# A change to a kernel

A Trainium2 kernel in raw Bass. Each change is traced through the code before it is run; then its result is given, and at the end why.

## The inputs

From the reference program:

~~~python
D_MODEL = 1024
BATCH = 1
SEQ = 1024
DEPTH = 2
GRID_W = 64
CTX_LEN = 256
HEAD_DIM = 64
ROPE_THETA = 10000.0
EPS = 1e-6
ATTN_SCALE = HEAD_DIM ** -0.5
Q_BLOCK = 128
ATT_WIDTH = D_MODEL // 2
ATT_HEADS = ATT_WIDTH // HEAD_DIM
ATT_KV_HEADS = ATT_HEADS // 4
ATT_GROUP = ATT_HEADS // ATT_KV_HEADS
ATT_KV_WIDTH = ATT_KV_HEADS * HEAD_DIM
POOL_WINDOWS = (2, 4, 8, 16)
POOL_WIDTH = D_MODEL // 4
POOL_GROUP_DIM = POOL_WIDTH // len(POOL_WINDOWS)
NA_WIDTH = D_MODEL // 4
NA_HEADS = NA_WIDTH // HEAD_DIM
NA_KH_MAX = 8
NA_KW = 16
MIX_WIDTH = ATT_WIDTH + POOL_WIDTH + NA_WIDTH
IN_SPLITS = (ATT_WIDTH, ATT_KV_WIDTH, ATT_KV_WIDTH, ATT_WIDTH,
             POOL_WIDTH, POOL_WIDTH,
             NA_WIDTH, NA_WIDTH, NA_WIDTH, NA_WIDTH)
IN_OFFSETS = tuple(int(o) for o in np.cumsum((0,) + IN_SPLITS))
IN_WIDTH = IN_OFFSETS[-1]
SPLIT_POINTS = IN_OFFSETS[1:-1]
DEPTH_2 = 1
CHUNK = 64
PLE_DIM = 256
FOX_HEADS = 8
FOX_HEAD_DIM = 64
RWKV_HEADS = 8
DECAY_LORA = 64
def setup_inputs(seed=0):
    out = dict(first_inputs(seed))
    for name, value in second_inputs(seed + 1).items():
        if name != "x":
            out[name + "_2"] = value
    return out
def setup_inputs(seed=0):
    import zlib
    import numpy as np
    out = dict(_drawn_inputs(seed))
    spreads = {}
    factors = {'att_q_gain': 8.0,
     'att_k_gain': 8.0,
     'pool_scale': 3.705,
     'na_q_gain': 8.0,
     'na_k_gain': 8.0,
     'na_rpb': 8.0,
     'k_k_2': 3.84,
     'gn_g_2': 4.255,
     'gn_b_2': 22.029,
     'g_ple_2': 200.0,
     'g_ffn_2': 3.304,
     'conv_b_2': 3.218,
     'p_2': 8.0,
     'w_ple_gate_2': 8.0,
     'w_ple_up_2': 8.0}
    for name, (base, spread) in spreads.items():
        noise = np.random.default_rng([zlib.crc32(name.encode()), seed]).standard_normal(out[name].shape)
        drawn = base * np.exp(spread * noise) if base else spread * noise
        out[name] = __import__('jax').numpy.asarray(drawn.astype(out[name].dtype))
    for name, factor in factors.items():
        out[name] = (out[name] * factor).astype(out[name].dtype)
    return out
~~~

## The kernel

This version passes the check below. Parts that the changes do not touch are left out, as marked.

~~~python
from contextlib import ExitStack
import concourse.bass as bass
import numpy as np
from concourse import mybir
ACT = mybir.ActivationFunctionType
ALU = mybir.AluOpType
AX_X = mybir.AxisListType.X
F32 = mybir.dt.float32
F32R = mybir.dt.float32r
P = 128
D = 1024
KD = D // P
SEQ = 1024
CTX = 256
TOK = SEQ + CTX
HD = 64
GRID_W = 64
ROWS = SEQ // GRID_W
DEPTH = 2
BANK = 512
NEG = -1e30
# ... lines 22 to 28 stand in the diff
RPB_ROW = 2 * GRID_W - 1
CHUNK = 64
D_FF = 2816
FF_TILES = D_FF // P
FF_PART = 8
FOX_TILES = 4
C_LOW = 32
R_TILES = 4
R_ALL = 3 * R_TILES + 2
R_HEADS = 2 * R_TILES
N_CHUNKS = SEQ // CHUNK
LEVELS = 6
GN_EPS = 64e-5
DECAY_RATE = float(np.exp(-0.5))
def constants():
    ident = np.eye(P, dtype=np.float32)
# ... lines 45 to 56 left out
    inv = np.zeros((P, 2, TOK), np.float32)
# ... lines 58 to 69 left out
    i, tt = np.arange(P)[:, None], np.arange(P)[None]
    same = (i // CHUNK) == (tt // CHUNK)
    strict = (same & (i < tt)).astype(np.float32)
    incl = (same & (i <= tt)).astype(np.float32)
    levels = []
# ... lines 75 to 79 left out
    heads = FOX_TILES * 2
    minus_row = np.zeros((P, heads * P), np.float32)
    for part in (0, C_LOW):
        minus_row[part:part + heads] = np.kron(-np.eye(heads), np.ones((1, P)))
    pick = np.zeros((P, NORM_TILES, 2 * NORM_TILES), np.float32)
    spread = np.zeros((2 * NORM_TILES, NORM_TILES, P), np.float32)
    for tile in range(NORM_TILES):
        for h in range(2):
            pick[h * HD:(h + 1) * HD, tile, 2 * tile + h] = 1.0 / HD
            spread[2 * tile + h, tile, h * HD:(h + 1) * HD] = 1.0
    running = np.ones((P, SEQ), np.float32)
    running[:, ::CHUNK] = 0.0
    return {
        "c_minus_row": minus_row, "c_running": running, "c_pick": pick, "c_spread": spread,
# ... lines 94 to 100 stand in the diff
        self.eng, self.sem, self.n = eng, sem, 0
    def done(self, ins):
        self.n = self.n + 1
        ins.then_inc(self.sem, 1)
        self.eng.wait_ge(self.sem, self.n)
class Program:
    def __init__(self, nc, ins, out, stack):
        self.nc, self.ins, self.out, self.stack = nc, ins, out, stack
        self.acc = stack.enter_context(nc.psum_tensor("acc", [P, 2, 3 * BANK], F32))
        self.aux = stack.enter_context(nc.psum_tensor("aux", [P, 2, BANK], F32))
        self.names = 0
        self.semaphores = []
    def sbuf(self, st, name, shape, dtype=F32, side="left"):
        self.names += 1
        return st.enter_context(self.nc.sbuf_tensor(f"{name}_{self.names}", shape, dtype, side=side))
    def pair(self, st, name, shape, side="left"):
        return (self.sbuf(st, name + "_hi", shape, F32R, side), self.sbuf(st, name + "_lo", shape, F32R, side))
    def sem(self, name):
        self.names += 1
        self.semaphores.append(self.nc.alloc_semaphore(f"{name}_{self.names}"))
        return self.semaphores[-1]
# ... lines 122 to 125 left out
def weight_tiles(w, col0=0):
    return lambda t: w[bass.ds(t + col0 // P, 1)].rearrange("t p k n -> p (t k) n")
def load(pg, pairs):
    loaded = pg.sem("operands_loaded")
    with pg.nc.Block() as block:
        @block.sync
        def _(sp):
            for dst, src in pairs:
                sp.dma_start(dst, src).then_inc(loaded, 16)
# ... lines 135 to 137 left out
class Weights:
    def __init__(self, pg, st, nk):
# ... lines 140 to 142 left out
        self.loaded = [pg.sem("weights_loaded") for _ in range(2)]
        self.rounded, self.parted = pg.sem("weights_rounded"), pg.sem("weights_parted")
        self.first_rounded = pg.sem("first_weights_rounded")
def stream_weights(sp, tile_of, w, n):
    with sp.Fori(0, n // 2) as i:
        for b in range(2):
            sp.wait_ge(w.parted, 2 * i + b + 1)
            sp.dma_start(w.raw[:, b], tile_of(2 * i + b)).then_inc(w.loaded[b], 16)
def part_first(nc, dve, w):
    dve.sem_inc(w.parted, 2)
# ... lines 153 to 168 left out
def multiply(nc, pe, w, rhs, acc, chunks, nk, acc_ready, acc_free, n, turns=1):
    hi, lo = rhs
    pe.sem_inc(acc_ready, 2)
# ... lines 172 to 184 left out
def flat(ap):
    return ap.rearrange("p a n -> p (a n)")
def gemm_store(pg, w_of, n, rhs, z, chunks, nk=KD, func=None):
    nc = pg.nc
    width = chunks[-1][0] + chunks[-1][1]
    with ExitStack() as st:
        w = Weights(pg, st, nk)
        acc_ready, acc_free = pg.sem("acc_ready"), pg.sem("acc_free")
        with nc.Block() as block:
# ... lines 194 to 206 left out
            def _(act):
                act.sem_inc(acc_free, 2)
# ... lines 209 to 213 left out
def gemm_gate(pg, w_of, n, rhs, y, y0, chunks, func=ACT.Silu):
# ... lines 215 to 219 left out
        acc_ready, acc_free = pg.sem("acc_ready"), pg.sem("acc_free")
# ... lines 221 to 248 left out
def gemm_residual(pg, w_of, n, rhs, x, parts, nk, store=None):
# ... lines 250 to 253 left out
        acc_ready, acc_free, stored = pg.sem("acc_ready"), pg.sem("acc_free"), pg.sem("stored")
# ... lines 255 to 285 left out
def feature_norm(pg, cn, x, h, width, parts):
    nc = pg.nc
    chunks = [c for c in BOTH if c[0] < width]
    with ExitStack() as st:
# ... lines 290 to 298 left out
        with nc.Block() as block:
            @block.scalar
            def _(act):
# ... lines 302 to 308 left out
                for k in range(KD):
                    act.wait_ge(scaled, len(parts) * (k + 1))
                    for c0, cw, a, shift in parts:
                        cols = slice(c0, c0 + cw)
                        nc.scalar.activation(hi[:, k, cols], u[:, k % 2, cols], ACT.Identity,
                                             bias=0.0 if shift is None else shift(k)).then_inc(rounded, 1)
# ... lines 315 to 348 left out
def part_tiles(pg, tiles, dst, loads=()):
# ... lines 350 to 352 left out
    loaded = pg.sem("operands_loaded")
# ... lines 354 to 372 left out
    nc, I = pg.nc, pg.ins
    chunks = [c for c in BOTH if c[0] < width]
    n = len(jobs)
    heads = 2 * n
# ... lines 377 to 383 left out
        loaded, sq_ready, sq_used = pg.sem("operands_loaded"), pg.sem("squares_ready"), pg.sem("squares_used")
        rms_ready, inverted, spread_ready, normed = pg.sem("rms_ready"), pg.sem("inverted"), pg.sem("spread_ready"), pg.sem("normed")
        rot_ready, rot_used, level_ready, done = pg.sem("rot_ready"), pg.sem("rot_used"), pg.sem("level_ready"), pg.sem("done")
# ... lines 387 to 466 left out
    turned, copied = pg.sem("turned"), pg.sem("copied")
# ... lines 468 to 474 left out
                    mm = nc.tensor.transpose(pg.aux[:, g % 2, j * P:(j + 1) * P], tile, cn["ident"][:])
# ... lines 476 to 483 left out
    turned, rounded, parted = pg.sem("turned"), pg.sem("rounded"), pg.sem("parted")
# ... lines 485 to 494 left out
                    mm = nc.tensor.transpose(pg.aux[:, j % 2, i * P:(i + 1) * P], tile, cn["ident"][:])
# ... lines 496 to 510 left out
        self.v_hi, self.v_lo, self.bias = v_hi, v_lo, bias
        self.out_rows, self.sum_rows = (slice(HD, P), slice(0, HD)) if ones_first else (slice(0, HD), slice(HD, P))
def softmax_attention(pg, cn, heads, q_cols, mask=None):
# ... lines 514 to 518 left out
        for q0, qn, tiles in head.blocks:
# ... lines 520 to 527 left out
        count, more, done = first_exp[h + 1] - first_exp[h], len(heads[h + 1].maxima) if h + 1 < n else 0, 0
# ... lines 529 to 544 left out
    with ExitStack() as st:
# ... lines 546 to 551 left out
        cleared, q_rounded, q_parted = pg.sem("cleared"), pg.sem("q_rounded"), pg.sem("q_parted")
        k_rounded, k_parted = pg.sem("k_rounded"), pg.sem("k_parted")
        max_scored, max_done = pg.sem("max_scored"), pg.sem("max_done")
        row_made, row_copied = pg.sem("row_made"), pg.sem("row_copied")
        scored, exp_done, p_parted = pg.sem("scored"), pg.sem("exp_done"), pg.sem("p_parted")
        added, out_copied, inverted = pg.sem("added"), pg.sem("out_copied"), [pg.sem("inverted") for _ in range(2)]
        divided, own = pg.sem("divided"), pg.sem("dve_step")
# ... lines 559 to 567 left out
        with nc.Block() as block:
# ... lines 569 to 636 left out
            def _(act):
                def copy_out(blk):
                    first, last, h, q0, qn = blocks[blk]
# ... lines 640 to 646 left out
                for kind, j, *i in order:
# ... lines 648 to 650 left out
                    elif kind == "exp":
                        h, blk, t, q0, qn, skip, masked = exps[j]
                        bias = heads[h].bias(t) if heads[h].bias else 0.0
# ... lines 654 to 663 left out
            def _(dve):
# ... lines 665 to 690 left out
                def invert(blk, piece):
                    first, last, h, q0, qn = blocks[blk]
# ... lines 693 to 713 left out
            def _(pool):
# ... lines 715 to 722 left out
                def divide(blk):
                    first, last, h, q0, qn = blocks[blk]
# ... lines 725 to 735 left out
def part_keys(pg, k, twice, rest):
    nc = pg.nc
    n = k.shape[0] // HD
    rounded, parted, cleared = pg.sem("rounded"), pg.sem("parted"), pg.sem("cleared")
# ... lines 740 to 758 left out
    done = pg.sem("middles_set")
# ... lines 760 to 771 left out
def attention(pg, cn, units, groups, cols, tiles, span):
# ... lines 773 to 775 left out
    for g, (u0, count, dst) in enumerate(groups):
# ... lines 777 to 780 left out
    with ExitStack() as st:
# ... lines 782 to 789 left out
        turned, turn_copied = pg.sem("turned"), pg.sem("turn_copied")
        out_ready, out_copied, own = pg.sem("out_ready"), pg.sem("out_copied"), pg.sem("dve_step")
        with nc.Block() as block:
            @block.tensor
            def _(pe):
# ... lines 795 to 804 left out
                def turn_group(v, i):
# ... lines 806 to 813 left out
                    mm.then_inc(turned, 1)
                def values(g):
                    u0, count, dst = groups[g]
# ... lines 817 to 838 left out
            def _(dve):
                step = Counter(dve, own)
                def copy_turn(v, i):
# ... lines 842 to 844 left out
                    dve.wait_ge(turned, first_turn[v] + i + 1)
# ... lines 846 to 871 left out
            def _(act):
                for u in range(n + 2):
                    v = u - 2
                    if u < n:
                        width = units[u][1]
                        act.wait_ge(max_ready, u + 1)
                        if v >= 0:
                            act.wait_ge(turned, first_turn[v + 1])
                        nc.scalar.activation(probs[:, u % 2, 0:width], pg.acc[:, u % 2, 0:width], ACT.Exp,
                                             bias=neg_max[:, u % 2:u % 2 + 1],
                                             accum_out=sums[:, u % 2:u % 2 + 1]).then_inc(exp_done, 1)
                    if v >= 0 and slot_of[v] == groups[group_of[v]][1] - 1:
                        g = group_of[v]
                        act.wait_ge(out_ready, g + 1)
                        nc.scalar.copy(groups[g][2], value[0:HD, 0:groups[g][1] * P]).then_inc(out_copied, 1)
            @block.gpsimd
            def _(pool):
                for u in range(n):
                    width = units[u][1]
                    pool.wait_ge(inv_ready, u + 1)
                    nc.gpsimd.tensor_scalar(probs[:, u % 2, 0:width], probs[:, u % 2, 0:width],
                                            inv_sums[:, u % 2:u % 2 + 1], None, ALU.mult).then_inc(probs_ready, 1)
# ... lines 894 to 918 stand in the diff
                    sp.wait_ge(beside, 16 * len(loads))
            @block.scalar
            def _(act):
                act.dma_start(cond[:, 0], I["c"]).then_inc(small, 16)
# ... lines 923 to 954 stand in the diff
def pooling(pg, l, z, out, parts):
    nc, I = pg.nc, pg.ins
    width = TOK if len(parts) == 2 else SEQ
    chunks = BOTH if len(parts) == 2 else MAIN
    with ExitStack() as st:
        inv = pg.sbuf(st, "inv_count", [P, 2, TOK])
# ... lines 961 to 963 left out
        loaded, own, cleared = pg.sem("operands_loaded"), pg.sem("dve_step"), pg.sem("weights_cleared")
        pooled, mixed = pg.sem("pooled"), pg.sem("mixed")
        with nc.Block() as block:
            @block.sync
            def _(sp):
                sp.dma_start(inv[:], I["c_inv"]).then_inc(loaded, 16)
                sp.dma_start(scale[:], I["pool_scale"][l]).then_inc(loaded, 16)
                sp.wait_ge(cleared, 1)
# ... lines 972 to 975 left out
            def _(pool):
                nc.gpsimd.memset(wts[:], 0.0).then_inc(cleared, 1)
            @block.vector
            def _(dve):
# ... lines 980 to 983 left out
                for s0, n in parts:
# ... lines 985 to 987 left out
                    for tile in range(2):
                        src, dst = pad
                        step.done(nc.vector.tensor_copy(src[:, tile, POOL_PAD:POOL_PAD + n], z[:, tile, s0:s0 + n]))
                        for level in range(2 * tile + 2):
# ... lines 992 to 1000 left out
                            src, dst = dst, src
# ... lines 1002 to 1005 left out
                dve.sem_inc(pooled, 1)
# ... lines 1007 to 1019 left out
def na_bias(pg, l, table, inner):
    nc, I = pg.nc, pg.ins
    rpb = I["na_rpb"]
    n = NA_SLOTS * GRID_W
    with ExitStack() as st:
# ... lines 1025 to 1028 left out
        cleared, loaded, own = pg.sem("cleared"), pg.sem("masks_loaded"), pg.sem("dve_step")
        placed = [pg.sem("diagonals_loaded") for _ in range(2)]
        flipped, masked = pg.sem("flipped"), pg.sem("masked")
        with nc.Block() as block:
            @block.sync
            def _(sp):
                sp.dma_start(mask[:], I["c_colmask"]).then_inc(loaded, 16)
                sp.dma_start(flip[:], I["c_flip"]).then_inc(loaded, 16)
                sp.wait_ge(cleared, 1)
                for h in range(NA_HEADS):
                    if h >= 2:
                        sp.wait_ge(flipped, h - 1)
                    for a in range(2):
                        first = (l * NA_HEADS + h) * 15 * RPB_ROW
                        src = bass.AP(rpb.tensor, first, [[1, GRID_W], [RPB_ROW, 15], [1, GRID_W]])
                        sp.dma_start(diag[a * 64:a * 64 + 64, h % 2, a:a + 15, :], src).then_inc(placed[h % 2], 16)
            @block.tensor
            def _(pe):
                pe.wait_ge(loaded, 32)
                for h in range(NA_HEADS):
                    pe.wait_ge(placed[h % 2], 32 * (h // 2 + 1))
# ... lines 1050 to 1056 left out
            def _(dve):
                step = Counter(dve, own)
                nc.vector.memset(diag[:], 0.0).then_inc(cleared, 1)
                dve.wait_ge(loaded, 32)
                step.done(nc.vector.tensor_scalar(fill[:], mask[:], -1.0, -NEG, ALU.add, ALU.mult))
                for h in range(NA_HEADS):
                    dve.wait_ge(flipped, h + 1)
                    across = lambda m: m[:].unsqueeze(1).to_broadcast([P, NA_SLOTS, GRID_W])
                    nc.vector.tensor_tensor(table[:, h], pg.acc[:, h % 2, 0:n].rearrange("p (a n) -> p a n", n=GRID_W),
                                            across(mask), ALU.mult).then_inc(masked, 1)
# ... lines 1067 to 1072 left out
def first_block(pg, cn, x_dram):
    nc, I = pg.nc, pg.ins
    with ExitStack() as both:
# ... lines 1076 to 1078 left out
        def norm_in(l, xT, loads):
            mod = mods[l]
# ... lines 1081 to 1087 left out
        for l in range(DEPTH):
            last = l == DEPTH - 1
            with ExitStack() as end:
# ... lines 1091 to 1094 left out
                mod = mods[l]
# ... lines 1096 to 1102 left out
def mixers(pg, cn, l, feats, st):
    nc, I = pg.nc, pg.ins
# ... lines 1105 to 1140 left out
        softmax_attention(pg, cn, [query_head(h) for h in range(8)], SEQ + q_ctx * P)
# ... lines 1142 to 1151 left out
    with ExitStack() as na:
# ... lines 1153 to 1167 left out
        units, groups = [], []
# ... lines 1169 to 1200 left out
        acc_ready, acc_free = pg.sem("acc_ready"), pg.sem("acc_free")
# ... lines 1202 to 1241 left out
        acc_ready, acc_free = pg.sem("acc_ready"), pg.sem("acc_free")
        raw_used, diff_ready, cleared = pg.sem("raw_used"), pg.sem("diff_ready"), pg.sem("cleared")
# ... lines 1244 to 1281 left out
        acc_ready, acc_free = pg.sem("acc_ready"), pg.sem("acc_free")
# ... lines 1283 to 1316 left out
        acc_ready, acc_free = pg.sem("acc_ready"), pg.sem("acc_free")
# ... lines 1318 to 1365 left out
def forget_sums(pg, cn, h, c_parts, minus_c):
    nc, I = pg.nc, pg.ins
    n = FOX_TILES * 2
    with ExitStack() as st:
# ... lines 1370 to 1372 left out
        bias = pg.sbuf(st, "b_f", [n, 1])
        logit, mag, soft, ones, c_sum = (pg.sbuf(st, k, [n, SEQ]) for k in ("logit", "magnitude", "softplus", "ones", "c_sum"))
        summed, c_rounded, turned = pg.sem("summed"), pg.sem("c_rounded"), pg.sem("turned")
        loaded, made, act_step, own = pg.sem("operands_loaded"), pg.sem("logits_made"), pg.sem("act_step"), pg.sem("dve_step")
# ... lines 1377 to 1392 left out
                    mm = nc.tensor.transpose(pg.aux[:, 0, t * n:(t + 1) * n], c_sum[:, t * P:(t + 1) * P], cn["ident"][0:n, 0:n])
# ... lines 1394 to 1423 left out
def forgetting_attention(pg, cn, h, yT):
    nc, I = pg.nc, pg.ins
    n_heads, n_tiles = FOX_TILES * 2, SEQ // P
    with ExitStack() as st:
# ... lines 1428 to 1443 left out
        with ExitStack() as prep:
            gains = pg.sbuf(prep, "gains", [P, 2])
            rows, masks = pg.sbuf(prep, "minus_row", [P, n_heads * P]), pg.sbuf(prep, "causal", [P, 2, P])
# ... lines 1447 to 1453 left out
        def forgetting_head(i):
# ... lines 1455 to 1466 left out
            return Head(q[lo:lo + HD, i // 2, :], maxima, blocks, yT[:, i // 2, :], k[:, i // 2, :], lambda t: beside_middle(v_hi, t, i),
                        lambda t: beside_middle(v_lo, t, i), k=k[lo:lo + HD, i // 2, :],
                        bias=lambda t: minus_c[:, t, i:i + 1], ones_first=i % 2 == 1)
        softmax_attention(pg, cn, [forgetting_head(i) for i in range(n_heads)], SEQ, mask=causal[:, 1, :])
def round_operands(pg, pairs):
    done = pg.sem("rounded")
# ... lines 1473 to 1478 left out
def rwkv_prepare(pg, cn, z, cols, a_in, b_in, bonus, end_decay):
    nc, I = pg.nc, pg.ins
    with ExitStack() as st:
        lora = pg.sbuf(st, "lora", [P, R_TILES * P])
        running = pg.sbuf(st, "running", [P, SEQ])
        sig, total, before, inv, cur, prev, rate, kk, sq = (
            pg.sbuf(st, k, [P, SEQ]) for k in ("sig", "total", "before", "inv_decay", "decay", "prev_decay", "rate", "kk", "sq"))
        loaded, turned = pg.sem("operands_loaded"), pg.sem("tanh_done")
# ... lines 1487 to 1489 left out
        own = pg.sem("dve_step")
        with nc.Block() as block:
# ... lines 1492 to 1497 left out
            def _(act):
                low = z[0:HD, 3 * R_TILES, :]
                nc.scalar.activation(low, low, ACT.Tanh).then_inc(turned, 1)
                gate = z[:, 3 * R_TILES + 1, :]
                nc.scalar.activation(gate, gate, ACT.Sigmoid).then_inc(turned, 1)
                for p in range(R_TILES):
# ... lines 1504 to 1506 left out
                    nc.scalar.activation(sig[:], pg.acc[:, 0, 0:SEQ], ACT.Sigmoid, bias=cols["w0_2"][:, p:p + 1]).then_inc(sig_ready, 1)
                    nc.scalar.activation(rate[:], pg.acc[:, 1, 0:SEQ], ACT.Sigmoid, bias=cols["a0_2"][:, p:p + 1]).then_inc(rate_ready, 1)
# ... lines 1509 to 1512 left out
                    nc.scalar.activation(inv[:], total[:], ACT.Exp, scale=DECAY_RATE).then_inc(decay_ready, 1)
                    nc.scalar.activation(prev[:], before[:], ACT.Exp, scale=-DECAY_RATE).then_inc(decay_ready, 1)
                    act.wait_ge(ksum_ready, p + 1)
                    nc.scalar.activation(sq[:], flat(pg.aux[:]), ACT.Sqrt, scale=float(HD)).then_inc(krms_ready, 1)
            @block.tensor
            def _(pe):
                pe.wait_ge(loaded, 48)
                pe.wait_ge(turned, 2)
                for p in range(R_TILES):
                    for part, lo, used in ((0, 0, sig_ready), (1, HD, rate_ready)):
                        if p >= 1:
                            pe.wait_ge(used, p)
# ... lines 1525 to 1540 left out
            def _(dve):
                step = Counter(dve, own)
                tt, stt = nc.vector.tensor_tensor, nc.vector.scalar_tensor_tensor
                dve.wait_ge(loaded, 48)
                for p in range(R_TILES):
# ... lines 1546 to 1549 left out
                    nc.vector.tensor_tensor_scan(total[:], running[:], sig[:], 0.0, ALU.mult, ALU.add).then_inc(total_ready, 1)
                    dve.wait_ge(total_ready, 2 * p + 1)
                    tt(before[:], total[:], sig[:], ALU.subtract).then_inc(total_ready, 1)
# ... lines 1553 to 1570 left out
                    stt(bonus[:, p, :], flat(pg.aux[:]), float(HD), v, ALU.mult, ALU.mult).then_inc(tile_done, 1)
                dve.wait_ge(tile_done, R_TILES)
def rwkv_scan(pg, cn, z, a_in, b_in, end_decay):
    nc, I = pg.nc, pg.ins
    H, n_tiles = R_HEADS, SEQ // P
    AB, AK, RB, RK, TURN_BK, TURN_V, FIRST = range(7)
    inner_steps = [AB, AK, RB, RK, TURN_BK, TURN_V, FIRST]
    for j in range(1, LEVELS):
        inner_steps += [("g", j)] + ([("t", j)] if j < LEVELS - 1 else []) + [("tt", j)]
    Q = len(inner_steps)
    at = {s: i for i, s in enumerate(inner_steps)}
# ... lines 1582 to 1584 left out
    for t in range(n_tiles):
        if t + 1 < n_tiles:
            done = 0
            for i, s in enumerate(inner_steps):
                order.append((t + 1, s, None))
                while done < len(outer_steps) and (done + 1) * Q <= (i + 1) * len(outer_steps):
                    order.append((t, None, outer_steps[done]))
                    done += 1
        else:
            order += [(t, None, s) for s in outer_steps]
    with ExitStack() as st:
        masks = {k: pg.sbuf(st, k, [P, P]) for k in ("strict", "incl")}
# ... lines 1597 to 1617 stand in the diff
        def slot(h):
            return h % 2 * (H // 2) + h // 2
        r_of = lambda h, t: head(z[:, 0:R_TILES, :], h, t)
        k_of = lambda h, t: head(z[:, R_TILES:2 * R_TILES, :], h, t)
        a_of = lambda h, t: head(a_in, h, t)
        b_of = lambda h, t: head(b_in, h, t)
        with nc.Block() as block:
            @block.sync
            def _(sp):
# ... lines 1627 to 1637 stand in the diff
                        lhs, rhs = {AB: (b_of, a_of), AK: (k_of, a_of), RB: (b_of, r_of), RK: (k_of, r_of)}[s]
                        for h in range(H):
                            mm = nc.tensor.matmul(heads[:, slot(h)], lhs(h, t), rhs(h, t), start=True, stop=True)
                    elif s == TURN_BK:
                        for i, src in enumerate((b_in, z[:, R_TILES:2 * R_TILES, :])):
                            for p in range(R_TILES):
                                c0 = i * BANK + p * P
                                mm = nc.tensor.transpose(dst[:, c0:c0 + P], src[:, p, t * P:(t + 1) * P], cn["ident"][:])
                    elif s == TURN_V:
                        for p in range(R_TILES):
                            mm = nc.tensor.transpose(dst[:, p * P:(p + 1) * P], z[:, 2 * R_TILES + p, t * P:(t + 1) * P], cn["ident"][:])
# ... lines 1649 to 1655 stand in the diff
                            pe.wait_ge(level_ready, t * LEVELS + j + 1)
                            pe.wait_ge(used, t * Q + (at[FIRST] if j == 1 else at["t", j - 1]) + 1)
                        else:
# ... lines 1659 to 1671 stand in the diff
                    rows, cols = slice(ci * CHUNK, (ci + 1) * CHUNK), slice(ci * CHUNK, (ci + 1) * CHUNK)
                    pair = lambda ap, p: ap[:, p, n * CHUNK:(n + 1) * CHUNK]
                    mine = lambda h: slice(h * CHUNK, (h + 1) * CHUNK)
                    value = lambda h: tok[rows, b, 2, h * HD:(h + 1) * HD]
                    if s == 0:
                        pe.wait_ge(state_ready, n + 1)
                        pe.wait_ge(used, t * Q + at[TURN_V] + 1)
# ... lines 1679 to 1687 left out
                    elif s == 1:
# ... lines 1689 to 1693 left out
                        for h in range(H):
                            nc.tensor.matmul(ps_y[:, mine(h)], value(h), rk_t[rows, b, slot(h), cols],
                                             start=False, stop=False, skip_group_check=True)
                        for p in range(R_TILES):
                            nc.tensor.matmul(ps_s[:, p * P:(p + 1) * P], tok[rows, b, 1, p * P:(p + 1) * P],
                                             tok[rows, b, 2, p * P:(p + 1) * P], start=(p == 0), stop=False, skip_group_check=True)
                    elif s == 2:
                        pe.wait_ge(x_copied, n + 1)
                        pe.wait_ge(used, (t + 1) * Q)
# ... lines 1703 to 1709 stand in the diff
                        for p in range(R_TILES):
                            mm = nc.tensor.matmul(ps_s[:, p * P:(p + 1) * P], tok[rows, b, 0, p * P:(p + 1) * P],
                                                  u_sb[rows, p * P:(p + 1) * P], start=False, stop=True, skip_group_check=True)
                        mm.then_inc(sum_ready, 1)
                        for h in range(H):
                            mm = nc.tensor.matmul(ps_y[:, mine(h)], u_sb[rows, mine(h)], rb_t[rows, b, slot(h), cols],
                                                  start=False, stop=True, skip_group_check=True)
                        mm.then_inc(y_ready, 1)
                for t, s_in, s_out in order:
                    if s_in is not None:
                        inner(t, s_in)
                    else:
                        outer(t, *s_out)
            @block.vector
            def _(dve):
                step = Counter(dve, own)
# ... lines 1726 to 1735 stand in the diff
                    elif s in (AK, RB, RK):
                        if t >= 2 and s == AK:
                            dve.wait_ge(y_ready, 2 * (t - 1))
                        dst, m = {AK: (ak_t, "strict"), RB: (rb_t, "incl"), RK: (rk_t, "incl")}[s]
                        op = tt(dst[:, b], heads, across(masks[m][:]), ALU.mult)
                    elif s == TURN_BK:
                        op = nc.vector.tensor_copy(tok[:, b, 0:2, :], src.rearrange("p (a n) -> p a n", a=2))
# ... lines 1743 to 1755 stand in the diff
                    if s == 3:
                        dve.wait_ge(sum_ready, n + 1)
                        if n >= 1:
                            dve.wait_ge(state_ready, n + 1)
                        sums = ps_s.rearrange("p (a n) -> p a n", a=R_TILES)
                        step.done(tt(state[0:HD, :, 0:HD], state[0:HD, :, 0:HD], sums[0:HD, :, 0:HD], ALU.add))
                        step.done(tt(state[HD:P, :, HD:P], state[HD:P, :, HD:P], sums[HD:P, :, HD:P], ALU.add))
                        tt(state[:], state[:], end_decay[:, :, n:n + 1].to_broadcast([P, R_TILES, P]), ALU.mult).then_inc(state_ready, 1)
                for t, s_in, s_out in order:
                    if s_in is not None:
                        inner(t, s_in)
                    else:
# ... lines 1768 to 1775 stand in the diff
                    if s == 0:
                        act.wait_ge(x_ready, n + 1)
                        nc.scalar.copy(x_sb[rows, :], ps_x).then_inc(x_copied, 1)
                    elif s == 2:
                        act.wait_ge(u_ready, n + 1)
                        nc.scalar.copy(u_sb[rows, :], ps_u).then_inc(u_copied, 1)
                    elif s == 3:
                        act.wait_ge(y_ready, n + 1)
                        tokens = slice(n * CHUNK, (n + 1) * CHUNK)
                        heads = ps_y.rearrange("p (a b n) -> p a b n", b=2, n=CHUNK)
                        for odd in range(2):
# ... lines 1787 to 1793 stand in the diff
                    if n >= 2:
                        pool.wait_ge(made, (n - 2) // LEVELS * Q + at["g", (n - 2) % LEVELS] + 1)
                    nc.gpsimd.tensor_tensor(level_t[:, n % 2], ab_t[:], across(levels[:, j, :]), ALU.mult).then_inc(level_ready, 1)
                for t in range(n_tiles):
# ... lines 1798 to 1806 stand in the diff
def rwkv_finish(pg, cn, z, cols, y, bonus):
    nc, I = pg.nc, pg.ins
    with ExitStack() as st:
        w = pg.sbuf(st, "w_gate_up", [P, R_TILES * P])
        sq, rstd = pg.sbuf(st, "sq", [P, SEQ]), pg.sbuf(st, "rstd", [P, SEQ])
        eps = pg.sbuf(st, "gn_eps", [P, 1])
        loaded, eps_made = pg.sem("operands_loaded"), pg.sem("eps_made")
        gate_ready, mean_ready, centred, sq_ready = pg.sem("gate_ready"), pg.sem("mean_ready"), pg.sem("centred"), pg.sem("sq_ready")
        var_ready, std_ready, done, own = pg.sem("var_ready"), pg.sem("std_ready"), pg.sem("tile_done"), pg.sem("dve_step")
        with nc.Block() as block:
# ... lines 1817 to 1839 left out
            def _(act):
                act.wait_ge(eps_made, 1)
                for p in range(R_TILES):
# ... lines 1843 to 1847 left out
                    nc.scalar.activation(rstd[:], pg.acc[:, 1, 0:SEQ], ACT.Sqrt, bias=eps[:]).then_inc(std_ready, 1)
            @block.vector
            def _(dve):
                step = Counter(dve, own)
                tt, stt = nc.vector.tensor_tensor, nc.vector.scalar_tensor_tensor
                nc.vector.memset(eps[:], GN_EPS).then_inc(eps_made, 1)
                for p in range(R_TILES):
                    col = lambda name: cols[name][:, p:p + 1]
                    dve.wait_ge(mean_ready, p + 1)
                    tt(y[:, p, :], y[:, p, :], pg.acc[:, 0, 0:SEQ], ALU.subtract).then_inc(centred, 1)
# ... lines 1858 to 1862 left out
                    tt(bonus[:, p, :], bonus[:, p, :], flat(pg.aux[:]), ALU.mult).then_inc(done, 1)
                dve.wait_ge(done, R_TILES)
def feed_forward_up(pg, h, conv, conv_b, t0, n, g):
    nc, I = pg.nc, pg.ins
    w_up = I["w_up_2"]
    hi, lo = g
    with ExitStack() as st:
# ... lines 1870 to 1872 left out
        acc_ready, raw_ready, raw_used = pg.sem("acc_ready"), pg.sem("raw_ready"), pg.sem("raw_used")
        cleared, conv_done, gelu_done = pg.sem("cleared"), pg.sem("conv_done"), pg.sem("gelu_done")
        gated, rounded, g_parted = pg.sem("gated"), pg.sem("rounded"), pg.sem("g_parted")
        with nc.Block() as block:
            @block.sync
            def _(sp):
                with sp.Fori(0, n) as i:
                    for b in range(2):
                        sp.wait_ge(w.parted, 2 * i + b + 1)
                        sp.dma_start(w.raw[:, b], weight_tiles(w_up, (t0 + b * FF_TILES) * P)(i)).then_inc(w.loaded[b], 16)
# ... lines 1883 to 1889 left out
            def _(act):
                act.sem_inc(raw_ready, 2)
                with act.Fori(0, n) as i:
                    for b in range(2):
                        act.wait_ge(acc_ready, 2 * i + b + 3)
                        act.wait_ge(raw_used, 2 * i + b + 1)
                        nc.scalar.copy(raw[:, b, 2:], pg.acc[:, b, 0:SEQ]).then_inc(raw_ready, 1)
# ... lines 1897 to 1900 left out
                    nc.scalar.copy(flat(hi[:, bass.ds(i, 1), :]), u[:, 0]).then_inc(rounded, 1)
            @block.vector
            def _(dve):
                part_first(nc, dve, w)
                stt = nc.vector.scalar_tensor_tensor
                for b in range(2):
                    nc.vector.memset(raw[:, b, 0:2], 0.0).then_inc(cleared, 1)
                dve.wait_ge(cleared, 2)
                dve.sem_inc(raw_used, 2)
                dve.sem_inc(g_parted, 1)
                with dve.Fori(0, n) as i:
                    for b in range(2):
# ... lines 1913 to 1916 left out
                        nc.vector.tensor_scalar(u[:, b], raw[:, b, 0:SEQ], col(conv[0]), col(conv_b), ALU.mult, ALU.add).then_inc(conv_done, 1)
# ... lines 1918 to 1931 left out
    nc, I = pg.nc, pg.ins
# ... lines 1933 to 1935 left out
        cols = {k: pg.sbuf(st, k, list(I[k].shape)) for k in names}
# ... lines 1937 to 1994 left out
def build(nc, ins, out):
    with ExitStack() as stack:
        pg = Program(nc, ins, out, stack)
        cn = {k: pg.sbuf(stack, k, [P, P]) for k in ("ident", "head_mean", "rot", "mean")}
        cn["eps"] = pg.sbuf(stack, "eps", [P, 1])
        pg.ones = pg.sbuf(stack, "ones", [P, 1])
        cn["ident_r"] = pg.sbuf(stack, "ident_rounded", [P, P], F32R)
        made = pg.sem("constants_made")
        loaded = pg.sem("constants_loaded")
# ... lines 2004 to 2074 left out
~~~

## The check

Each version is built for the chip and then run in the instruction-level simulator with its race detector on. The run must end, and the outputs must be finite and agree with the reference within bounds. A version can fail by a data race, a semaphore race, a deadlock, NaN or inf, wrong values, a read of memory that it has not written, or a refusal by the build. The simulator fills memory that was never written with NaN and refuses most reads of bytes that still belong to an earlier tile.

## Change 1, to the kernel above

~~~diff
--- before.py
+++ after.py
@@ -22,7 +22,6 @@
 EPS = 1e-6
 ATTN_SCALE = HD ** -0.5
 POOL_PAD = 8
-MOD_SLOTS = 6
 NORM_TILES = 8
 NA_HEADS = 4
 NA_SLOTS = 16
@@ -94,7 +93,7 @@
         "c_ident": ident, "c_head_mean": head_mean, "c_rot": rot, "c_flip": np.kron(np.eye(2), np.eye(GRID_W)[::-1]).astype(np.float32),
         "c_cos": np.cos(ang).astype(np.float32), "c_sin": np.sin(ang).astype(np.float32),
         "c_inv": inv, "c_colmask": col, "c_causal": np.stack([causal, causal.T], 1),
-        "c_strict": strict, "c_incl": incl, "c_levels": np.stack(levels, 1),
+        "c_strict": strict, "c_incl": incl, "c_same": np.concatenate([np.eye(CHUNK, dtype=np.float32)] * 2, 0), "c_levels": np.stack(levels, 1),
     }
 class Counter:
     def __init__(self, eng, sem):
@@ -894,25 +893,28 @@
 def modulation(pg, cn, l, mod, gain_x, gain_c, loads):
     nc, I = pg.nc, pg.ins
     n = 3 * KD
+    wide = BANK // P
+    groups = n // wide
     with ExitStack() as st:
-        slots = pg.sbuf(st, "weights", [P, MOD_SLOTS, KD, P])
+        slots = pg.sbuf(st, "weights", [P, 2, wide, KD, P])
         cond = pg.sbuf(st, "cond", [P, 2, KD])
         act_c = pg.sbuf(st, "act_c", [P, KD, 2])
+        rows = pg.sbuf(st, "rows", [2, n * P])
         bias = pg.sbuf(st, "bias", [P, n])
         gain = pg.sbuf(st, "gain", [P, KD])
-        loaded = [pg.sem("weights_loaded") for _ in range(MOD_SLOTS)]
-        small, acc_ready, acc_free = pg.sem("small_loaded"), pg.sem("acc_ready"), pg.sem("acc_free")
-        cond_ready, own, beside = pg.sem("cond_ready"), pg.sem("dve_step"), pg.sem("operands_loaded")
+        loaded = [pg.sem("weights_loaded") for _ in range(2)]
+        small, acc_ready, copied = pg.sem("small_loaded"), pg.sem("acc_ready"), pg.sem("row_copied")
+        cond_ready, turned, beside, own = pg.sem("cond_ready"), pg.sem("turned"), pg.sem("operands_loaded"), pg.sem("dve_step")
         with nc.Block() as block:
-            def stream(queue, first):
-                tile_of = weight_tiles(I["w_mod"][l])
-                with queue.Fori(0, n // MOD_SLOTS) as i:
-                    for b in range(first, MOD_SLOTS, 2):
-                        queue.wait_ge(acc_ready, MOD_SLOTS * i + b + 1)
-                        queue.dma_start(slots[:, b], tile_of(MOD_SLOTS * i + b)).then_inc(loaded[b], 16)
+            def fetch(queue, g):
+                if g >= 2:
+                    queue.wait_ge(acc_ready, g - 1)
+                tiles = I["w_mod"][l, g * wide:(g + 1) * wide].rearrange("t p k n -> p t k n")
+                queue.dma_start(slots[:, g % 2], tiles).then_inc(loaded[g % 2], 16)
             @block.sync
             def _(sp):
-                stream(sp, 0)
+                for g in range(0, groups, 2):
+                    fetch(sp, g)
                 for dst, src in loads:
                     sp.dma_start(dst, src).then_inc(beside, 16)
                 if loads:
@@ -923,32 +925,36 @@
                 act.dma_start(cond[:, 1], I["c_ctx"]).then_inc(small, 16)
                 act.dma_start(bias[:], I["b_mod"][l]).then_inc(small, 16)
                 act.dma_start(gain[:], I["norm_gain"][l]).then_inc(small, 16)
+                fetch(act, 1)
                 act.wait_ge(small, 64)
                 nc.scalar.activation(act_c[:].rearrange("p k s -> p s k"), cond[:], ACT.Silu).then_inc(cond_ready, 1)
-                stream(act, 1)
+                for g in range(groups):
+                    act.wait_ge(acc_ready, g + 1)
+                    nc.scalar.copy(rows[:, g * BANK:(g + 1) * BANK], pg.acc[0:2, g % 2, 0:BANK]).then_inc(copied, 1)
+                    if g % 2 == 1 and g + 2 < groups:
+                        fetch(act, g + 2)
             @block.tensor
             def _(pe):
                 pe.wait_ge(cond_ready, 1)
-                pe.sem_inc(acc_ready, MOD_SLOTS)
-                with pe.Fori(0, n // MOD_SLOTS) as i:
-                    for b in range(MOD_SLOTS):
-                        pe.wait_ge(loaded[b], 16 * i + 16)
-                        pe.wait_ge(acc_free, MOD_SLOTS * i + b + 1)
-                        for k in range(KD):
-                            mm = nc.tensor.matmul(pg.acc[:, b % 2, 0:2], slots[:, b, k, :], act_c[:, k, :],
-                                                  start=(k == 0), stop=(k == KD - 1))
-                        mm.then_inc(acc_ready, 1)
+                for g in range(groups):
+                    pe.wait_ge(loaded[g % 2], 16 * (g // 2 + 1))
+                    if g >= 2:
+                        pe.wait_ge(copied, g - 1)
+                    for k in range(KD):
+                        mm = nc.tensor.matmul(pg.acc[0:2, g % 2, 0:BANK], act_c[:, k, :], slots[:, g % 2, :, k, :],
+                                              start=(k == 0), stop=(k == KD - 1))
+                    mm.then_inc(acc_ready, 1)
+                pe.wait_ge(copied, groups)
+                for m in range(n):
+                    mm = nc.tensor.transpose(pg.aux[:, 0, 2 * m:2 * m + 2], rows[:, m * P:(m + 1) * P], cn["ident"][0:2, 0:2])
+                mm.then_inc(turned, 1)
             @block.vector
             def _(dve):
                 step = Counter(dve, own)
                 dve.wait_ge(small, 64)
-                dve.sem_inc(acc_free, 2)
-                with dve.Fori(0, n // 2) as i:
-                    for b in range(2):
-                        dve.wait_ge(acc_ready, 2 * i + b + MOD_SLOTS + 1)
-                        nc.vector.tensor_scalar(flat(mod[:, bass.ds(2 * i + b, 1), :]), pg.acc[:, b, 0:2],
-                                                bias[:, bass.ds(2 * i + b, 1)], None, ALU.add).then_inc(acc_free, 1)
-                dve.wait_ge(acc_free, n + 2)
+                dve.wait_ge(turned, 1)
+                step.done(nc.vector.tensor_tensor(mod[:], pg.aux[:, 0, 0:2 * n].rearrange("p (m s) -> p m s", s=2),
+                                                  bias[:].unsqueeze(2).to_broadcast([P, n, 2]), ALU.add))
                 for s, g in ((0, gain_x), (1, gain_c)):
                     step.done(nc.vector.tensor_scalar(g[:], mod[:, KD:2 * KD, s], 1.0, None, ALU.add))
                     step.done(nc.vector.tensor_tensor(g[:], g[:], gain[:], ALU.mult))
@@ -1597,21 +1603,26 @@
         levels = pg.sbuf(st, "levels", [P, LEVELS, P])
         ab_t = pg.sbuf(st, "ab_t", [P, H, P])
         level_t = pg.sbuf(st, "level_t", [P, 2, H, P])
-        inv = pg.sbuf(st, "inverse", [P, H, P])
-        inv_t = pg.sbuf(st, "inverse_t", [P, 2, H, P])
-        g_sb = pg.sbuf(st, "g", [P, H, P])
+        same = pg.sbuf(st, "same", [P, CHUNK])
+        inv = pg.sbuf(st, "inverse", [P, H, CHUNK])
+        inv_t = pg.sbuf(st, "inverse_t", [P, 2, H, CHUNK])
+        g_sb = pg.sbuf(st, "g", [P, H, CHUNK])
+        inv_t_diag, g_diag = pg.sbuf(st, "inverse_t_diagonal", [P, H, P]), pg.sbuf(st, "g_diagonal", [P, H, P])
         ak_t, rb_t, rk_t = (pg.sbuf(st, k, [P, 2, H, P]) for k in ("ak_t", "rb_t", "rk_t"))
         tok = pg.sbuf(st, "token_major", [P, 2, 3, R_TILES * P])
         x_sb, u_sb = pg.sbuf(st, "x", [P, H * CHUNK]), pg.sbuf(st, "u", [P, H * CHUNK])
         state = pg.sbuf(st, "state", [P, R_TILES, P])
         region = [pg.acc[:, b, 0:SEQ] for b in range(2)]
         by_head = [r.rearrange("p (h n) -> p h n", h=H) for r in region]
+        below = [r[:, 0:H * CHUNK].rearrange("p (h n) -> p h n", h=H) for r in region]
+        chunk_rows = [slice(c * CHUNK, (c + 1) * CHUNK) for c in range(2)]
         ps_x, ps_u = pg.aux[0:CHUNK, 0, :], pg.aux[0:CHUNK, 1, :]
         ps_s, ps_y = pg.acc[:, 0, SEQ:SEQ + BANK], pg.acc[0:CHUNK, 1, SEQ:SEQ + BANK]
         loaded, made, used = pg.sem("masks_loaded"), pg.sem("inner_made"), pg.sem("inner_used")
         level_ready, start_ready, pool_step = pg.sem("level_ready"), pg.sem("inverse_started"), pg.sem("pool_step")
         x_ready, x_copied, u_ready, u_copied = pg.sem("x_ready"), pg.sem("x_copied"), pg.sem("u_ready"), pg.sem("u_copied")
         sum_ready, state_ready, y_ready, y_copied = pg.sem("sum_ready"), pg.sem("state_ready"), pg.sem("y_ready"), pg.sem("y_copied")
+        g_placed, start_placed, inv_placed, cleared = pg.sem("g_placed"), pg.sem("start_placed"), pg.sem("inverse_placed"), pg.sem("cleared")
         own = pg.sem("dve_step")
         def head(ap, h, t):
             return ap[h % 2 * HD:(h % 2 + 1) * HD, h // 2, t * P:(t + 1) * P]
@@ -1627,11 +1638,12 @@
                 sp.dma_start(masks["strict"][:], I["c_strict"]).then_inc(loaded, 16)
                 sp.dma_start(masks["incl"][:], I["c_incl"]).then_inc(loaded, 16)
                 sp.dma_start(levels[:], I["c_levels"]).then_inc(loaded, 16)
+                sp.dma_start(same[:], I["c_same"]).then_inc(loaded, 16)
             @block.tensor
             def _(pe):
                 def inner(t, s):
                     q = t * Q + at[s]
-                    dst, heads = region[q % 2], by_head[q % 2]
+                    dst, heads, out = region[q % 2], by_head[q % 2], below[q % 2]
                     if q >= 2:
                         pe.wait_ge(used, q - 1)
                     if s in (AB, AK, RB, RK):
@@ -1649,7 +1661,7 @@
                     elif s == FIRST:
                         pe.wait_ge(level_ready, t * LEVELS + 1)
                         for h in range(H):
-                            mm = nc.tensor.matmul(heads[:, h], level_t[:, t * LEVELS % 2, h, :], cn["ident"][:], start=True, stop=True)
+                            mm = nc.tensor.matmul(out[:, h], level_t[:, t * LEVELS % 2, h, :], same[:], start=True, stop=True)
                     else:
                         kind, j = s
                         if kind == "g":
@@ -1659,13 +1671,18 @@
                             pe.wait_ge(used, t * Q + at["g", j] + 1)
                             if j == 1:
                                 pe.wait_ge(start_ready, t + 1)
+                                pe.wait_ge(start_placed, 2 * (t + 1))
                             else:
                                 pe.wait_ge(used, t * Q + at["tt", j - 1] + 1)
+                            if kind == "tt":
+                                pe.wait_ge(g_placed, 2 * (t * (LEVELS - 1) + j))
+                            elif j >= 2:
+                                pe.wait_ge(inv_placed, 2 * (t * (LEVELS - 3) + j - 1))
                         for h in range(H):
                             lhs, rhs = {"g": (level_t[:, (t * LEVELS + j) % 2, h, :], inv[:, h, :]),
-                                        "t": (inv_t[:, t % 2, h, :], g_sb[:, h, :]),
-                                        "tt": (g_sb[:, h, :], inv_t[:, t % 2, h, :])}[kind]
-                            mm = nc.tensor.matmul(heads[:, h], lhs, rhs, start=True, stop=True)
+                                        "t": (inv_t_diag[:, h, :], g_sb[:, h, :]),
+                                        "tt": (g_diag[:, h, :], inv_t[:, t % 2, h, :])}[kind]
+                            mm = nc.tensor.matmul(out[:, h], lhs, rhs, start=True, stop=True)
                     mm.then_inc(made, 1)
                 def outer(t, ci, s):
                     n, b = 2 * t + ci, t % 2
@@ -1703,7 +1720,7 @@
                         if n >= 1:
                             pe.wait_ge(u_copied, n)
                         for h in range(H):
-                            mm = nc.tensor.matmul(ps_u[:, mine(h)], inv_t[rows, b, slot(h), cols], x_sb[rows, mine(h)], start=True, stop=True)
+                            mm = nc.tensor.matmul(ps_u[:, mine(h)], inv_t[rows, b, slot(h), :], x_sb[rows, mine(h)], start=True, stop=True)
                         mm.then_inc(u_ready, 1)
                     else:
                         pe.wait_ge(u_copied, n + 1)
@@ -1726,10 +1743,11 @@
                 tt = nc.vector.tensor_tensor
                 across = lambda m: m.unsqueeze(1).to_broadcast([P, H, P])
                 nc.vector.memset(state[:], 0.0).then_inc(state_ready, 1)
-                dve.wait_ge(loaded, 48)
+                nc.vector.memset(g_diag[:], 0.0).then_inc(cleared, 1)
+                dve.wait_ge(loaded, 64)
                 def inner(t, s):
                     q, b = t * Q + at[s], t % 2
-                    src, heads = region[q % 2], by_head[q % 2]
+                    src, heads, out = region[q % 2], by_head[q % 2], below[q % 2]
                     dve.wait_ge(made, q + 1)
                     if s == AB:
                         op = tt(ab_t[:], heads, across(masks["strict"][:]), ALU.mult)
@@ -1743,13 +1761,15 @@
                     elif s == TURN_V:
                         op = nc.vector.tensor_copy(tok[:, b, 2, :], src[:, 0:BANK])
                     elif s == FIRST:
-                        op = tt(inv[:], heads, across(cn["ident"][:]), ALU.add)
+                        op = tt(inv[:], out, same[:].unsqueeze(1).to_broadcast([P, H, CHUNK]), ALU.add)
                     elif s[0] == "g":
-                        op = nc.vector.tensor_copy(g_sb[:], heads)
+                        if t * (LEVELS - 1) + s[1] >= 2:
+                            dve.wait_ge(g_placed, 2 * (t * (LEVELS - 1) + s[1] - 1))
+                        op = nc.vector.tensor_copy(g_sb[:], out)
                     elif s[0] == "t":
-                        op = tt(inv[:], inv[:], heads, ALU.add)
+                        op = tt(inv[:], inv[:], out, ALU.add)
                     else:
-                        op = tt(inv_t[:, b], inv_t[:, b], heads, ALU.add)
+                        op = tt(inv_t[:, b], inv_t[:, b], out, ALU.add)
                     op.then_inc(used, 1)
                 def outer(t, ci, s):
                     n = 2 * t + ci
@@ -1768,8 +1788,26 @@
                         outer(t, *s_out)
             @block.scalar
             def _(act):
+                def place(dst, src, placed):
+                    for c, rows in enumerate(chunk_rows):
+                        nc.scalar.copy(dst[rows, :, rows], src[rows]).then_inc(placed, 1)
+                act.wait_ge(cleared, 1)
                 for t, s_in, s_out in order:
                     if s_out is None:
+                        if s_in == FIRST:
+                            act.wait_ge(start_ready, t + 1)
+                            if t >= 2:
+                                act.wait_ge(y_ready, 2 * (t - 1))
+                            for rows in chunk_rows:
+                                nc.scalar.copy(inv_t[rows, t % 2], inv_t_diag[rows, :, rows]).then_inc(start_placed, 1)
+                        elif isinstance(s_in, tuple) and s_in[0] == "g":
+                            act.wait_ge(used, t * Q + at[s_in] + 1)
+                            if t * (LEVELS - 1) + s_in[1] >= 2:
+                                act.wait_ge(made, t * Q + at[s_in])
+                            place(g_diag, g_sb, g_placed)
+                        elif isinstance(s_in, tuple) and s_in[0] == "tt" and s_in[1] < LEVELS - 2:
+                            act.wait_ge(used, t * Q + at[s_in] + 1)
+                            place(inv_t_diag, inv_t[:, t % 2], inv_placed)
                         continue
                     ci, s = s_out
                     n, rows = 2 * t + ci, slice(ci * CHUNK, (ci + 1) * CHUNK)
@@ -1787,7 +1825,7 @@
                             nc.scalar.copy(a_in[odd * HD:(odd + 1) * HD, :, tokens], heads[:, :, odd, :]).then_inc(y_copied, 1)
             @block.gpsimd
             def _(pool):
-                pool.wait_ge(loaded, 48)
+                pool.wait_ge(loaded, 64)
                 across = lambda m: m.unsqueeze(1).to_broadcast([P, H, P])
                 def level(t, j):
                     n = t * LEVELS + j
@@ -1798,9 +1836,10 @@
                     pool.wait_ge(used, t * Q + at[AB] + 1)
                     level(t, 0)
                     pool.wait_ge(level_ready, t * LEVELS + 1)
-                    if t >= 2:
-                        pool.wait_ge(y_ready, 2 * (t - 1))
-                    nc.gpsimd.tensor_tensor(inv_t[:, t % 2], level_t[:, t * LEVELS % 2], across(cn["ident"][:]), ALU.add).then_inc(start_ready, 1)
+                    if t >= 1:
+                        pool.wait_ge(made, (t - 1) * Q + at["t", LEVELS - 2] + 1)
+                    first = level_t[:, t * LEVELS % 2]
+                    nc.gpsimd.tensor_tensor(inv_t_diag[:], first, across(cn["ident"][:]), ALU.add).then_inc(start_ready, 1)
                     pool.wait_ge(start_ready, t + 1)
                     for j in range(1, LEVELS):
                         level(t, j)
~~~

### Trace

1. The hunks, in the diff's order.
 - `MOD_SLOTS` goes, and the constant `c_same` ([128, 64], two stacked 64-identities) arrives.
 - `modulation`: `slots` becomes [P,2,4,8,128], `rows` [2,3072] is new. Matmuls write `acc[0:2, g%2, 0:512]`, and transposes write `aux[:,0,0:48]`. Semaphores are `loaded[2]`, `acc_ready`, `copied`, `turned`.
 - `rwkv_scan` buffers: `inv`, `inv_t`, `g_sb` shrink to 64 columns. `same`, `inv_t_diag`, `g_diag` and four semaphores are new.
 - PE: new `out` views, operands and waits. DVE: compact evacuations and a `g_placed` wait. ACT: placement copies. Pool: start goes into `inv_t_diag`.

2. Modulation weight flow. n=24, wide=4, groups=6. SP fetches g=0, then 2 after `acc_ready`>=1, then 4 after >=3. ACT fetches 1, then 3 after copying g=1, then 5 after copying g=3. PE waits `loaded[g%2]` at 16, 16, 32, 32, 48, 48. Could two DMAs share one count? Fetch 2 is issued only when `acc_ready`>=1, which needs matmul group 0, which needed `loaded[0]`>=16 already full. Fetch 5 needs `acc_ready`>=4, so group 3 has consumed slot 1. At most one DMA per semaphore is in flight, and no slot is overwritten early.

3. Modulation PSUM. Group g writes the first bank of `acc[:, g%2]`, 512 fp32 = 2 KiB, one whole bank. ACT copies after `acc_ready`>=g+1; PE at g=2 waits `copied`>=1, at g=5 `copied`>=4. PE and ACT are therefore on different banks. Each chain has `start` at k=0 only, and one open group per bank. The rhs `slots[:, g%2, :, k, :]` is [128,4,128], steps 1024 and 1, 512 moving elements; the output lists them flat as 512. Element counts and order agree (t, then n), so row column 512g+128t+n is output feature (4g+t)*128+n. Whether the builder wants equal rank is not shown; the counts match.

4. Transposes. PE waits `copied`>=6, so all 3072 columns of `rows` are written. Each takes [2,128] with `ident[0:2,0:2]` into two columns: [128,2] at 2m. In fp32 the 24 flags clear bits only, not data. DVE waits `turned`>=1, set by the last transpose, and matmuls complete in program order. Adding `bias` broadcast over s gives `mod[P,24,2]`, the layout the old `flat(mod[:, ds, :])` had. `step.done` waits before the gains read `mod`. `cn["ident"]` must be loaded by then; that load lies in left-out lines of `build`.

5. Deadlock in modulation? ACT issues fetch 1 before its first wait, and its fetch 3 follows copy 1, when `acc_ready`>=2 already holds. PE at g=3 needs `copied`>=2 and fetch 3; both come from ACT without a PE step beyond g=1. No cycle. Space: slots grow 8 KiB and `rows` takes 12 KiB; the total cannot be formed from the printed lines.

6. Scan algebra. Q=21: AB0, AK1, RB2, RK3, BK4, V5, FIRST6, g1=7, t1=8, tt1=9, ..., g4=16, t4=17, tt4=18, g5=19, tt5=20. With block-diagonal levels, `level_t.T @ same` yields the block's 64 columns per row, and `inv = out + same`. g is `level_t.T @ inv`, compact. t needs a block-diagonal lhsT, supplied by `inv_t_diag`. tt uses `g_diag.T @ inv_t`. Are the off-diagonal blocks zero? `g_diag` is memset by DVE and ACT waits `cleared`; `inv_t_diag` is rewritten whole by Pool each tile as level plus identity. The u matmul takes all 64 compact columns in place of `cols`.

7. `same` before its first read. Four DMAs increment `loaded` to 64; DVE and Pool wait 64. PE FIRST waits `level_ready`, which Pool signals after its wait for 64. Closed.

8. g placement. DVE at g_j writes `g_sb` after `g_placed`>=2(5t+j-1): t=0, j=2 waits 2; t=1, j=1 waits 10; t=7, j=5 waits 78. ACT makes two increments per g, so these are exactly all earlier placements. ACT overwrites `g_diag` after `made`>=21t+at[g]: for g2 that is step 9, tt1, its last reader. For g1 of t=1 the count 28 covers tt5 of tile 0. PE tt_j waits 2(5t+j), the current placement. Every side of this buffer is ordered.

9. `inv_t_diag` and `inv_t`. ACT places after tt1, tt2, tt3 (j<4): six increments per tile. PE t2 of tile 0 waits 2, t4 waits 6, t2 of tile 1 waits 8; they match. ACT writes after `used` of tt_j, later than t_j's read. Does DVE tt_{j+1} overwrite `inv_t` under ACT's read? PE t_{j+1} waits `inv_placed` before tt_{j+1} runs, for j up to 3. After tt4 there is no placement, and no t5 exists to need it.

10. Start. Pool for t>=1 waits `made`>=(t-1)21+18, the end of t4, the last reader of the old `inv_t_diag`; t4 itself waited for the last placement, so ACT's writes are behind too. ACT then copies the diagonal blocks into `inv_t[rows, t%2]` after `start_ready`>=t+1 and, for t>=2, `y_ready`>=2(t-1). At t=2 that is 2, both chunks of tile 0, whose u matmuls precede y on PE. The `y_ready` wait removed from Pool has moved here with the writer. PE t1 and tt1 wait `start_placed`>=2(t+1), so ACT's copy precedes DVE's first update as well.

11. Can ACT now stall the lockstep? It walks the same `order`. At FIRST it needs Pool's start, hence `used` of AB in the same tile, earlier in the order. At g it needs `used` of that g, where DVE needs only an earlier placement. At tt likewise. PE t_j waits only on ACT items at earlier positions. The `y_ready` wait concerns outer steps of t-2, which precede inner(t). No cycle appears. Pool's `made` wait is already implied by `used` of AB.

12. Banks. `below` is the first 512 columns of each region, one bank; eight closed groups of [128,64] do not accumulate across heads. PE at q still waits `used`>=q-1, and ACT's new copies touch only SBUF. Partition starts 0 and 64 on ACT are ordinary quadrant starts. Scan space changes by +256 bytes: 8 KiB removed, 8 KiB plus 256 added.

13. Weighing. No printed line leaves an access unordered, a count unreachable or a value displaced. The riskiest new access is ACT's read of `inv_t` into `inv_t_diag` beside DVE's next update, closed by `pe.wait_ge(inv_placed, 2 * (t * (LEVELS - 3) + j - 1))`. Residual doubt rests on modulation's 20 KiB growth and the three-dimensional rhs. The forecast is a pass.

Verdict before the run: it passes the check (chance of passing: 83 in 100).

### Result

The version passed the check.

## Why change 1 passed

A near version failed with a data race:

~~~text
PsumBankConflict: PSUM bank conflict (core 0): Activation READ(acc) and the earlier DVE READ(acc) both use PSUM bank 3, partitions 0-31, and nothing orders them: the earlier instruction is DVE instruction #1380 and engine Activation is only synchronized with DVE instructions through #1379.
Prior Instruction I-22474 : DVE TensorCopy wait:S[inner_made_694]>=8 out=[dt.float32@g_683_set:[[512, 128], [1, 512]]] in=[dt.float32@acc_set+1536:[[3072, 128], [1, 512]]]  update:S[inner_used_695]++1
[cut]
~~~

From that version to this one:

~~~diff
--- before.py
+++ after.py
@@ -1647,7 +1647,4 @@
                     if q >= 2:
                         pe.wait_ge(used, q - 1)
-                        before = inner_steps[(q - 2) % Q]
-                        if isinstance(before, tuple) and before[0] == "g":
-                            pe.wait_ge(g_placed, 2 * ((q - 2) // Q * (LEVELS - 1) + before[1]))
                     if s in (AB, AK, RB, RK):
                         lhs, rhs = {AB: (b_of, a_of), AK: (k_of, a_of), RB: (b_of, r_of), RK: (k_of, r_of)}[s]
@@ -1767,4 +1764,6 @@
                         op = tt(inv[:], out, same[:].unsqueeze(1).to_broadcast([P, H, CHUNK]), ALU.add)
                     elif s[0] == "g":
+                        if t * (LEVELS - 1) + s[1] >= 2:
+                            dve.wait_ge(g_placed, 2 * (t * (LEVELS - 1) + s[1] - 1))
                         op = nc.vector.tensor_copy(g_sb[:], out)
                     elif s[0] == "t":
@@ -1803,6 +1802,8 @@
                                 nc.scalar.copy(inv_t[rows, t % 2], inv_t_diag[rows, :, rows]).then_inc(start_placed, 1)
                         elif isinstance(s_in, tuple) and s_in[0] == "g":
-                            act.wait_ge(made, t * Q + at[s_in] + 1)
-                            place(g_diag, below[(t * Q + at[s_in]) % 2], g_placed)
+                            act.wait_ge(used, t * Q + at[s_in] + 1)
+                            if t * (LEVELS - 1) + s_in[1] >= 2:
+                                act.wait_ge(made, t * Q + at[s_in])
+                            place(g_diag, g_sb, g_placed)
                         elif isinstance(s_in, tuple) and s_in[0] == "tt" and s_in[1] < LEVELS - 2:
                             act.wait_ge(used, t * Q + at[s_in] + 1)
~~~

The near version broke at the `g` step. The PSUM result of that step is needed twice: compact in `g_sb` and block-diagonal in `g_diag`.

In the near version ACT ran `place(g_diag, below[(t * Q + at[s_in]) % 2], g_placed)` after `made`, the same signal that released DVE's copy. The message shows that pair: a DVE copy waiting `inner_made` >= 8 and reading `acc_set+1536`. That is step 7 of tile 0, `g` at level 1; region 1 starts at column 1536, bank 3. ACT read the same bank and nothing ordered the two. The deciding rule comes from the message, and the Trainium skill's PSUM page agrees: ScalarE and VectorE may not access one bank and quadrant together, two reads included.

In this version ACT waits `used` at `t * Q + at[s_in] + 1` and reads `g_sb` in SBUF, so the PSUM bank has one reader. The old PE wait on `g_placed` protected the bank from the next write while ACT read it, and is no longer needed. The move creates a new reuse hazard on `g_sb`. DVE closes it by waiting `g_placed` >= 2(5t + j - 1) before overwriting. For `g_diag`, PE's `g_placed` wait before `tt` orders the read after ACT's placement, and ACT's wait on `made` at `t * Q + at[s_in]` orders the next placement after the last `tt` that read it.

The trace in hindsight. The forecast was right. Step 12 decided it: ACT's new copies in the scan touch only SBUF, and in the code the PSUM results of the inner steps are still evacuated by DVE alone. Step 8 closed what that choice costs, the reuse of `g_sb` and `g_diag`; its counts 2, 10, 78 and 28 recompute. Step 13 named the `inv_t` placement as riskiest, whereas the near version broke at the `g` placement.

The pass settles step 3's doubt about the three-dimensional rhs and step 5's open space total for build and simulator. Step 4 rested on left-out lines for the load of `cn["ident"]`. A run on a chip: not run.

To carry over. When a change gives a second engine a copy of a matmul result, check whether both engines read the PSUM bank on the same signal. If the copy is taken from the SBUF tile instead, check that the tile's next writer waits for the copy.
